# A change to a kernel

A Trainium2 kernel in raw Bass. Each change is traced through the code before it is run; then its result is given, and at the end why.

## The inputs

From the reference program:

~~~python
D_MODEL = 1024
BATCH = 1
SEQ = 2048
DEPTH = 1
N_MIXERS = 2
N_LRU = (DEPTH + N_MIXERS - 1) // N_MIXERS
N_SSD = DEPTH // N_MIXERS
CONV_W = 4
EPS = 1e-6
LRU_WIDTH = D_MODEL
LRU_HEADS = 8
LRU_BLOCK = LRU_WIDTH // LRU_HEADS
LRU_C = 8.0
SSD_D_INNER = 2 * D_MODEL
SSD_HEAD_DIM = 64
SSD_HEADS = SSD_D_INNER // SSD_HEAD_DIM
SSD_GROUPS = 4
SSD_HPG = SSD_HEADS // SSD_GROUPS
SSD_STATE = 128
SSD_CHUNK = 128
SSD_CONV_DIM = SSD_D_INNER + 2 * SSD_GROUPS * SSD_STATE
SSD_IN_DIM = SSD_D_INNER + SSD_CONV_DIM + SSD_HEADS
N_EXPERTS = 16
N_EXPERT_GROUPS = 4
EXPERTS_PER_GROUP = N_EXPERTS // N_EXPERT_GROUPS
TOP_K = 2
D_EXPERT = D_MODEL // 4
kernel_name = "hybrid_rglru_ssd_grouped_moe_adaln"
~~~

The reference program's inputs, by name, type and shape:

~~~text
x: float32 [1, 2048, 1024]
c: float32 [1, 1024]
ada_w: float32 [1, 1024, 6144]
ada_b: float32 [1, 6144]
norm1_g: float32 [1, 1024]
norm2_g: float32 [1, 1024]
lru_w_in: float32 [1, 1024, 2048]
lru_conv_w: float32 [1, 4, 1024]
lru_conv_b: float32 [1, 1024]
lru_wa: float32 [1, 8, 128, 128]
lru_ba: float32 [1, 1024]
lru_wx: float32 [1, 8, 128, 128]
lru_bx: float32 [1, 1024]
lru_lambda: float32 [1, 1024]
lru_w_out: float32 [1, 1024, 1024]
ssd_w_in: float32 [0, 1024, 5152]
ssd_conv_w: float32 [0, 4, 3072]
ssd_conv_b: float32 [0, 3072]
ssd_dt_bias: float32 [0, 32]
ssd_a_log: float32 [0, 32]
ssd_d: float32 [0, 32]
ssd_norm_g: float32 [0, 2048]
ssd_w_out: float32 [0, 2048, 1024]
router_w: float32 [1024, 16]
router_b: float32 [16]
moe_w_gate: float32 [1, 16, 1024, 256]
moe_w_up: float32 [1, 16, 1024, 256]
moe_w_down: float32 [1, 16, 256, 1024]
final_norm_g: float32 [1024]
~~~

## The kernel

This version passes the check below. Parts that the changes do not touch are left out, as marked.

~~~python
import concourse.bass as bass
from concourse import mybir
from contextlib import ExitStack
F32 = mybir.dt.float32
F32R = mybir.dt.float32r
I32 = mybir.dt.int32
ALU = mybir.AluOpType
ACT = mybir.ActivationFunctionType
AX = mybir.AxisListType
ds = bass.ds
P = 128
D = 1024
S = 2048
KD = D // P
NT = S // P
NB = 512
EPS = 1e-6
LRU_C = 8.0
CONV = 4
VROWS = 4 + CONV + 3
HALF = S // 2
E = 16
G = 4
PER = E // G
FE = 256
TOPK = 2
MAXB = S * TOPK // P + E
LEAD = 3
WE = KD * 2 * FE + FE // P * D
SLOTS = E * S
# ... lines 31 to 36 stand in the diff
    assert (n - ramp) % bufs == 0 and ramp % bufs == 0
    def step(s):
        for stage, lag in stages:
            if 0 <= s - lag < n:
                stage(s - lag, (s - lag) % bufs)
    for s in range(ramp):
        step(s)
    with eng.Fori(0, (n - ramp) // bufs) as i:
        for u in range(bufs):
            for stage, lag in stages:
# ... lines 47 to 53 stand in the diff
        def sb(n, s, d=F32):
            at[n] = at32()
            return ctx.enter_context(nc.sbuf_tensor(n, s, d))
        at = {}
        over = lambda n, s, base, skip=0: nc.alloc_sbuf_tensor_at(n, s, F32, offset=at[base] + 4 * skip)
        ps = lambda n, s: ctx.enter_context(nc.psum_tensor(n, s, F32))
        hT_hi, hT_lo = sb("hT_hi", [P, KD, S], F32R), sb("hT_lo", [P, KD, S], F32R)
        ada = over("n_ada", [P, KD, 2 * D], "hT_hi")
        zT = over("n_zT", [P, KD, S], "hT_lo")
        raw = {"x": sb("raw_x", [P, KD, P]), "g": sb("raw_g", [P, KD, P])}
        whi = {"x": sb("wx_hi", [P, KD, P], F32R), "g": sb("wg_hi", [P, KD, P], F32R)}
        wlo = {"x": sb("wx_lo", [P, KD, P], F32R), "g": sb("wg_lo", [P, KD, P], F32R)}
        gw = sb("gate_w", [P, 2, P])
        gwh, gwl = sb("gate_w_hi", [P, 2, P], F32R), sb("gate_w_lo", [P, 2, P], F32R)
        vec, dec = sb("v_cols", [P, VROWS, KD]), sb("decay", [P, 2, KD])
        lam, cb, gb, cw = vec[:, 0], vec[:, 1], vec[:, 2:4], vec[:, 4:4 + CONV]
        shift, scale, norm_g = vec[:, 8], vec[:, 9], vec[:, 10]
        sp_t = sb("sp_t", [P, 6, KD])
        ct, cth = sb("n_c", [P, KD]), sb("n_cth", [P, KD])
        ssq, std, rstd = [sb(n, [P, NT]) for n in ("n_ssq", "n_std", "n_rstd")]
        xu = sb("xu", [P, 2, CONV - 1 + NB])
# ... lines 75 to 91 left out
        raw_in = {"x": sem("raw_x_in"), "g": sem("raw_g_in")}
        c_in, rows_in, ada_in = sem("c_in"), sem("rows_in"), [sem(f"ada_in{k}") for k in range(KD // 2)]
        x_in = [sem(f"x_in{u}") for u in range(len(XT))]
        cth_ready, cond_ready, acc_step = sem("cth_ready"), sem("cond_ready"), sem("acc_step")
        rows_and_sums, vec_ready = sem("rows_and_sums"), sem("vec_ready")
        ssq_ready, std_ready, diag_ready = [sem(n) for n in ("ssq_ready", "std_ready", "diag_ready")]
        turned, zT_ready, v_dve, v_act = sem("turned"), sem("zT_ready"), sem("v_dve"), sem("v_act")
        hi_ready, lo_ready = sem("hi_ready"), sem("lo_ready")
        hi_done = {"x": sem("wx_hi_done"), "g": sem("wg_hi_done")}
        lo_done = {"x": sem("wx_lo_done"), "g": sem("wg_lo_done")}
        gw_in = sem("gw_in")
        s_a, s_b = sem("sp_a"), sem("sp_b")
        gw_hi_done, gw_lo_done, xbh_done, xbl_done = [sem(n) for n in ("gw_hi_done", "gw_lo_done", "xbh_done", "xbl_done")]
        x_mm, g_mm, gate_mm = sem("x_mm"), sem("g_mm"), sem("gate_mm")
        xu_ready, halo_ready, tap0, tap1, tap2, conv = [sem(n) for n in
                                                       ("xu_ready", "halo_ready", "tap0", "tap1", "tap2", "conv")]
        tr_ready, ti_ready, a_ready, sq_ready, m_ready = [sem(n) for n in
                                                          ("tr_ready", "ti_ready", "a_ready", "sq_ready", "m_ready")]
        root_ready, ix_ready, b_ready, scan_ready, carried, gelu, y_ready, y_out = [sem(n) for n in
                          ("root_ready", "ix_ready", "b_ready", "scan_ready", "carried", "gelu", "y_ready", "y_out")]
        stg_in = [sem("stg_in0"), sem("stg_in1")]
# ... lines 113 to 118 stand in the diff
        NH = HALF // NB
        TH = HALF // P
        XR = len(XT)
        block = ctx.enter_context(nc.Block())
        def channels(eng, body):
            body(0, False)
            with eng.Fori(1, KD - 1) as j:
                body(j, False)
            body(KD - 1, True)
        @block.sync
        def _(sp):
            def load_gate(j):
                sp.nop(nofuse=True)
                sp.dma_start(raw["g"][:], w_v[:, :, ds(j * P, P)]).then_inc(raw_in["g"], 16)
            def load_gw(j):
                sp.nop(nofuse=True)
                sp.dma_start(gw[:, 0], io["lru_wa"][0, ds(j, 1)].rearrange("o i q -> (o i) q")).then_inc(gw_in, 16)
                sp.dma_start(gw[:, 1], io["lru_wx"][0, ds(j, 1)].rearrange("o i q -> (o i) q")).then_inc(gw_in, 16)
            def store_y(j, h):
                sp.wait_ge(y_ready, 2 * j + h + 1)
                sp.nop(nofuse=True)
                sp.dma_start(y_v[:, ds(j, 1), h * TH:(h + 1) * TH, :].rearrange("p o t n -> p (o t) n"),
                             M[:].rearrange("p (t n) -> p t n", n=P)).then_inc(y_out, 16)
            def fill_pads(j):
                sp.nop(nofuse=True)
                for i in range(E // KD):
                    for t in slots:
                        sp.dma_start(t[ds(j * (E // KD * S) + i * S, P), :], io["x"][0, 0:P, :]).then_inc(pad_filled, 16)
            def body(j, last):
                if not last:
                    sp.wait_ge(lo_done["x"], j + 1)
                    sp.dma_start(raw["x"][:], w_v[:, :, ds(j * P + (D + P), P)]).then_inc(raw_in["x"], 16)
# ... lines 151 to 160 left out
            assert KD == 4 * D // NB
            def load_bias(m):
                sp.nop(nofuse=True)
                sp.dma_start(mrow[:], io["ada_b"][0:1, ds(m * NB + 2 * D, NB)]).then_inc(bias_in, 16)
            def store_mod(m):
                sp.wait_ge(mrow_ready, m + 1)
                sp.nop(nofuse=True)
                sp.dma_start(mod_dram[0:1, ds(m * NB, NB)], mrow[:]).then_inc(mo, 16)
                sp.wait_ge(mo, m * 16 + 16)
            def load_tile(it):
                if it >= XR:
                    sp.wait_ge(turned, it - XR + 1)
                sp.dma_start(xt[it % XR][:], io["x"][0, it * P:(it + 1) * P, :]).then_inc(x_in[it % XR], 16)
            sp.dma_start(ct[:], io["c"][0].rearrange("(p k) -> p k", k=KD)).then_inc(c_in, 16)
            load_tile(0)
            by_row = lambda a: a.rearrange("(r n) -> r n", n=P)
            rows = [(io[n][0], KD) for n in ("lru_lambda", "lru_conv_b", "lru_ba", "lru_bx")]
            rows += [(io["lru_conv_w"][0].rearrange("w d -> (w d)"), CONV * KD), (io["ada_b"][0, 0:2 * D], 2 * KD),
                     (io["norm1_g"][0], KD)]
            r0 = 0
            for src, n in rows:
                sp.dma_start(vrow[r0:r0 + n, :], by_row(src)).then_inc(rows_in, 16)
                r0 += n
            for it in range(1, XR):
                load_tile(it)
            sp.dma_start(raw["x"][:], w_v[:, :, D:D + P]).then_inc(raw_in["x"], 16)
            load_gate(0)
            load_gw(0)
            load_bias(0)
# ... lines 190 to 195 stand in the diff
            sp.wait_ge(pad_filled, 16 * 2 * E)
        @block.scalar
        def _(act):
            ada_v = io["ada_w"][0].rearrange("(p k) n -> p k n", k=KD)
            for q in range(KD // 2):
                act.dma_start(ada[:, 2 * q:2 * q + 2], ada_v[:, 2 * q:2 * q + 2, 0:2 * D]).then_inc(ada_in[q], 16)
            act.wait_ge(c_in, 16)
            nc.scalar.activation(cth[:], ct[:], ACT.Tanh, scale=0.5).then_inc(cth_ready, 1)
            def convert(br, j):
                act.wait_ge(raw_in[br], 16 * (j + 1))
                nc.scalar.activation(whi[br][:], raw[br][:], ACT.Copy).then_inc(hi_done[br], 1)
            def squares(it):
                act.wait_ge(x_in[it % XR], it // XR * 16 + 16)
                act.wait_ge(ssq_ready, it)
                nc.scalar.activation(junk[:], xt[it % XR][:], ACT.Square, accum_out=ssq[:, it:it + 1]).then_inc(ssq_ready, 1)
                act.wait_ge(ssq_ready, it + 1)
                nc.scalar.activation(std[:, it:it + 1], ssq[:, it:it + 1], ACT.Sqrt, scale=1.0 / D,
                                     bias=cst["eps"][:]).then_inc(std_ready, 1)
            def evacuate(it):
                act.wait_ge(turned, it + 1)
                nc.scalar.activation(zT[:, :, it * P:(it + 1) * P], pt[it % 2][:].rearrange("p (k n) -> p k n", k=KD),
                                     ACT.Copy).then_inc(zT_ready, 1)
            def finish_group(g):
# ... lines 219 to 221 left out
                for m in range(KD // 2):
# ... lines 223 to 226 left out
                    nc.scalar.activation(hT_hi[:, e, toks], zT[:, e, toks], ACT.Copy).then_inc(hi_ready, 1)
                    act.wait_ge(v_act, g * KD // 2 + m + 1)
                    nc.scalar.activation(hT_hi[:, o, toks], zT[:, o, toks], ACT.Copy).then_inc(hi_ready, 1)
            for it in range(4):
                squares(it)
            for it in range(4, 14):
# ... lines 233 to 241 left out
                if it == 8:
                    convert("g", 0)
                    act.wait_ge(gw_in, 32)
                    nc.scalar.activation(gwh[:], gw[:], ACT.Copy).then_inc(gw_hi_done, 1)
                if it == 10:
# ... lines 247 to 249 left out
                    nc.scalar.activation(xu[:, 0, 0:CONV - 1], zero[:], ACT.Copy).then_inc(halo_ready, 1)
# ... lines 251 to 278 left out
            def gelus(hh, first):
                for n in range(NH):
                    act.wait_ge(g_mm, hh * NH + n + 1)
# ... lines 282 to 287 left out
            def branch(j, hh, n, begins, ends):
# ... lines 289 to 292 left out
                nc.scalar.activation(xu[:, n, CONV - 1:], px[n][:], ACT.Copy).then_inc(xu_ready, 1)
# ... lines 294 to 300 left out
            def halo(c, n, ends_channel):
# ... lines 302 to 304 left out
                nc.scalar.activation(xu[:, 1 - n, 0:CONV - 1], tail, ACT.Copy).then_inc(halo_ready, 1)
            def high_xb(c, n):
# ... lines 307 to 309 left out
                nc.scalar.activation(XBh[:], XB[:, n * NB:(n + 1) * NB], ACT.Copy).then_inc(xbh_done, 1)
            def body(j, last):
                begins = not at_least(j, 1)
                for h in range(2):
# ... lines 314 to 317 left out
                    if h == 0 and not begins:
                        act.wait_ge(g_mm, 4 * j)
# ... lines 320 to 322 left out
                    if h == 0 and not begins:
                        act.wait_ge(gw_in, 32 * (j + 1))
                        act.wait_ge(gate_mm, 4 * j)
                        nc.scalar.activation(gwh[:], gw[:], ACT.Copy).then_inc(gw_hi_done, 1)
# ... lines 327 to 359 left out
        def _(dve):
            nc.vector.memset(zero[:], 0.0).then_inc(cond_ready, 1)
            dve.wait_ge(cth_ready, 1)
            nc.vector.scalar_tensor_tensor(cond[:], cth[:], 1.0, ct[:], ALU.add, ALU.mult).then_inc(cond_ready, 1)
            dve.wait_ge(cond_ready, 2)
            nc.vector.tensor_scalar(cond[:], cond[:], 0.5, None, ALU.mult).then_inc(cond_ready, 1)
            dve.wait_ge(cond_ready, 3)
            def weigh(k):
# ... lines 368 to 370 left out
                if k == 0:
                    nc.vector.tensor_scalar(acc[:], ada[:, 0], cond[:, 0:1], None, ALU.mult).then_inc(acc_step, 1)
                else:
                    nc.vector.scalar_tensor_tensor(acc[:], ada[:, k], cond[:, k:k + 1], acc[:], ALU.mult, ALU.add)\
                        .then_inc(acc_step, 1)
            def diagonal(it):
# ... lines 377 to 381 left out
                nc.vector.tensor_scalar(diag[:, it % 2], cst["ident"][:], rstd[:, it:it + 1], None, ALU.mult)\
# ... lines 383 to 390 left out
            def finish_group(g):
# ... lines 392 to 397 left out
                for k in range(KD):
# ... lines 399 to 401 left out
                    nc.vector.tensor_tensor(hT_lo[:, k, toks], zT[:, k, toks], hT_hi[:, k, toks].bitcast(F32),
                                            ALU.subtract).then_inc(lo_ready, 1)
            def low_weights(br, j):
                dve.wait_ge(hi_done[br], j + 1)
                nc.vector.tensor_tensor(wlo[br][:], raw[br][:], whi[br][:].bitcast(F32), ALU.subtract).then_inc(lo_done[br], 1)
            def low_gates(j):
                dve.wait_ge(gw_hi_done, j + 1)
                nc.vector.tensor_tensor(gwl[:], gw[:], gwh[:].bitcast(F32), ALU.subtract).then_inc(gw_lo_done, 1)
# ... lines 410 to 498 left out
            def low_xb(c, n):
# ... lines 500 to 502 left out
                nc.vector.tensor_tensor(XBl[:], XB[:, n * NB:(n + 1) * NB], XBh[:].bitcast(F32), ALU.subtract).then_inc(xbl_done, 1)
# ... lines 504 to 542 left out
        def _(pool):
            ada_v = io["ada_w"][0].rearrange("(p k) n -> p k n", k=KD)
# ... lines 545 to 553 left out
            def body(m, last):
                for k in range(KD):
# ... lines 556 to 558 left out
                    if k == 0:
# ... lines 560 to 562 left out
                        nc.gpsimd.tensor_scalar(macc[:], stg[:, q % 2, k % KH], cond[:, k:k + 1], 0.0, ALU.mult, ALU.add).then_inc(ma, 1)
# ... lines 564 to 566 left out
                    nc.gpsimd.tensor_scalar(mtmp[:], stg[:, q % 2, k % KH], cond[:, k:k + 1], 0.0, ALU.mult, ALU.add).then_inc(mt, 1)
# ... lines 568 to 580 left out
        def _(pe):
# ... lines 582 to 590 left out
            nc.tensor.transpose(pg[0][:, 0:VROWS * KD], vrow[:], cst["ident"][0:VROWS * KD, 0:VROWS * KD]).then_inc(rows_and_sums, 1)
# ... lines 592 to 594 left out
            for b in range(2 * KD):
                last = nc.tensor.matmul(pg[1][:, b:b + 1], acc[:, b * P:(b + 1) * P], cst["ones"][:, 0:1], start=True, stop=True)
# ... lines 597 to 608 left out
            def body(j, last):
# ... lines 610 to 623 left out
                def mod_sum():
# ... lines 625 to 627 left out
                    nc.tensor.matmul(pmod[:], cst["ones"][:], macc[:], start=True, stop=True).then_inc(msum, 1)
                for h in range(2):
                    hh = 2 * j + h
                    if h == 0:
                        pe.wait_ge(lo_done["x"], j + 1)
                    for n in range(NH):
                        if at_least(j, 1) or h:
                            pe.wait_ge(xu_ready, hh * NH + n - 1)
                        project("x", px[n], (h * NH + n) * NB, not at_least(j, 1)).then_inc(x_mm, 1)
                        if h == 0 and not at_least(j, 1):
                            turn(12 + 2 * n)
                            turn(13 + 2 * n)
                    if h == 1:
                        if not at_least(j, 1):
                            pe.wait_ge(zT_ready, NT)
                        mod_sum()
                    if h == 0:
                        pe.wait_ge(lo_done["g"], j + 1)
                    for n in range(NH):
                        if at_least(j, 1) or h:
                            pe.wait_ge(gelu, hh * NH + n - 1)
                        project("g", pg[n], (h * NH + n) * NB).then_inc(g_mm, 1)
                        gates(h, n)
            channels(pe, body)
DOWN = KD * 2 * FE
NQ = 4
QAT = (0, 3 * 2 * FE, 6 * 2 * FE, DOWN, WE)
QLOADS = (2, 2, 2, 1)
def expert_at(i):
    return i % G * PER + i // G
def load_quarter(sp, io, w, raws, i, q):
    raw, arrived = raws[q][:], w["in"][q]
    src = lambda t: io[t][0, expert_at(i)].rearrange("(k p) f -> p k f", p=P)
    if q == NQ - 1:
        sp.dma_start(raw.rearrange("p (k n) -> p k n", n=D), src("moe_w_down")).then_inc(arrived, 16)
    else:
        ks = slice(QAT[q] // (2 * FE), QAT[q + 1] // (2 * FE))
        dst = raw.rearrange("p (k a f) -> p k a f", a=2, f=FE)
        sp.dma_start(dst[:, :, 0], src("moe_w_gate")[:, ks]).then_inc(arrived, 16)
        sp.dma_start(dst[:, :, 1], src("moe_w_up")[:, ks]).then_inc(arrived, 16)
def out_and_route(nc, ctx, sem, cst, io, dr, tab, w, g2row):
    if True:
        sb = lambda n, s, d=F32: ctx.enter_context(nc.sbuf_tensor(n, s, d))
        ps = lambda n, s: ctx.enter_context(nc.psum_tensor(n, s, F32))
        wo_hi, wo_lo, yh, yl = w["wo_hi"], w["wo_lo"], w["yh"], w["yl"]
        at = -(-nc.sbuf_base // 32) * 32
# ... lines 674 to 679 stand in the diff
        yt = sb("b_yt", [P, 2, D])
        ssq, var, root0, part, rstd = [sb(n, [P, 2]) for n in ("b_ssq", "b_var", "b_root0", "b_part", "b_rstd")]
        nhalf = sb("b_nhalf", [P, 1])
        rw, rwm = sb("router_w", [P, KD, E]), sb("router_wm", [P, KD, E])
        rb, shw, lconst = sb("router_b", [P, E]), sb("shift_w", [P, E]), sb("logit_const", [P, E])
        cols = sb("mod_cols", [P, 3, KD])
        fill = x2[:, RING - 1].bitcast(I32).rearrange("p (r c) -> p r c", c=4)
        fillf = sb("rec_fill_f", [P, 2])
        GT = 2
        lg, prob, work, work2, oh1, oh2, mask, place = [sb(n, [P, GT, E]) for n in
                                                        ("lg", "prob", "work", "work2", "oh1", "oh2", "mask", "place")]
        mx, m1, m2, vm = [sb(n, [P, GT]) for n in ("d_mx", "d_m1", "d_m2", "d_vm")]
        gs, gq = sb("d_gs", [P, GT, G]), sb("d_gq", [P, GT, G])
        larger, smaller = sb("larger", [P, GT * G, 2]), sb("smaller", [P, GT * G, 2])
        posf, later = sb("posf", [P, TOPK, GT]), sb("later", [P, TOPK, GT])
        pos, first_pos = sb("pos", [P, TOPK, NT], I32), sb("first_pos", [P, NT], I32)
        rec = sb("rec", [P, TOPK, NT, 4], I32)
        token = sb("token", [P, TOPK, NT])
        below, rank_w = sb("below", [P, P]), sb("rank_w", [P, E])
        base, origin, thresh = sb("base", [P, E]), sb("origin", [P, E]), sb("thresh", [P, E])
        nblk, ends, ones_e, span, limit, limit_step = [sb(n, [P, E]) for n in
                                                       ("nblk", "ends", "ones_e", "span", "limit", "limit_step")]
        cmp = sb("cmp", [P, E, E])
        block_no, ones_b = sb("block_no", [P, MAXB]), sb("ones_b", [P, MAXB])
        first, sole, second, flag = [sb(n, [P, MAXB]) for n in ("d_first", "d_sole", "d_second", "d_flag")]
        cmpb, rows3 = [yt[:, u, 0:MAXB * E].rearrange("p (b e) -> p b e", e=E) for u in range(2)]
        eb, par, rowf = sb("eb", [P, MAXB]), sb("par", [P, MAXB]), sb("rowf", [P, MAXB])
        po = [ps("po0", [P, D]), ps("po1", [P, D])]
        pt = ps("b_pt", [P, D])
        pl, prank = ps("pl", [P, NB]), ps("prank", [P, 2, NB // 2])
        w["psum"] = {"gu": pl, "tp": pt, "pa": prank[:].rearrange("p a b -> p (a b)"), "pd": po[0], "last_pd": po[1]}
        consts, cleared, fill_set = sem("d_consts"), sem("d_cleared"), sem("fill_set")
# ... lines 712 to 718 stand in the diff
        sent = [sem(f"b_sent{r}") for r in range(RING)]
        sent_x, tabled = sem("b_sent_x"), sem("tabled")
        w.update(sent=sent, sent_x=sent_x, tabled=tabled)
        yhi, ylo, mm, gated, resid = sem("b_yhi"), sem("b_ylo"), sem("b_mm"), sem("b_gated"), sem("b_resid")
        sqd, root_step, rooted, scaled, shifted = sem("b_sq"), sem("b_root_step"), sem("b_rooted"), sem("b_scaled"), sem("b_shifted")
        turned, hT_ready, routed, logit = sem("b_turned"), sem("b_hT_s"), sem("b_routed"), sem("b_logit")
        last_shifted = sem("b_last_shifted")
        cols_ready, shw_sum = sem("cols_ready"), sem("shw_sum")
        exp_in, exp_out, mask_ready, ranked, placed = [sem(n) for n in
                                                       ("exp_in", "exp_out", "mask_ready", "ranked", "placed")]
        dve_done = sem("d_step")
        w_v = io["lru_w_out"][0].rearrange("(k p) n -> k p n", p=P)
        y_v = dr["y"].rearrange("t p j n -> t p (j n)")
        wide = lambda a, k: a.unsqueeze(2).to_broadcast([a.shape[0], a.shape[1], k])
        row = lambda a, k: a.unsqueeze(1).to_broadcast([P, k, a.shape[-1]])
        def out_sync(sp):
            def load_y(it):
                if it >= 2:
                    sp.wait_ge(ylo, it - 1)
                sp.dma_start(yt[:, it % 2], y_v[it]).then_inc(y_in[it % 2], 16)
            def load_x(it):
                if it >= RING:
                    sp.wait_ge(sent[it % RING], 80)
                elif it == RING - 1:
# ... lines 743 to 749 stand in the diff
            sp.dma_start(g1row[:], dr["mod"][0, 0:D].partition_broadcast(P)).then_inc(g1_in, 16)
            with nc.allow_non_contiguous_dma(reason="small vectors by channel"):
                for i, src in enumerate((dr["mod"][0, D:2 * D], dr["mod"][0, 2 * D:3 * D], io["norm2_g"][0])):
                    sp.dma_start(cols[:, i], src.rearrange("(k p) -> p k", p=P), allow_slow_non_contiguous=True)\
                        .then_inc(cols_in, 16)
            sp.dma_start(rw[:], io["router_w"].rearrange("(k p) e -> p k e", p=P)).then_inc(cols_in, 16)
            sp.dma_start(rb[:], io["router_b"].partition_broadcast(P)).then_inc(cols_in, 16)
            load_x(1)
            for dst, q in ((sh2, 1), (sc2, 2), (g2row, 3)):
                sp.dma_start(dst[:], dr["mod"][0, q * D:(q + 1) * D].partition_broadcast(P)).then_inc(rows_in, 16)
            sp.dma_start(gain[:], io["norm2_g"][0].partition_broadcast(P)).then_inc(rows_in, 16)
            sp.wait_ge(fill_set, 2)
            sp.dma_start(dr["rec"].rearrange("(p r) c -> p r c", p=P), fill).then_inc(filled, 16)
            for it in range(2, NT):
                load_y(it)
                load_x(it)
            for q in range(2):
                load_quarter(sp, io, w, w["raw"], 0, q)
            sp.wait_ge(mm, NT)
            for q in range(2, NQ):
                load_quarter(sp, io, w, w["raw"], 0, q)
        def out_scalar(act):
            def high(it):
                u = it % 2
                act.wait_ge(y_in[u], it // 2 * 16 + 16)
                if it >= 2:
                    act.wait_ge(mm, it - 1)
                nc.scalar.activation(yh[u][:], yt[:, u], ACT.Copy).then_inc(yhi, 1)
            def squares(it):
                act.wait_ge(resid, it + 1)
                if it >= 2:
                    act.wait_ge(rooted, it - 1)
                nc.scalar.activation(gy[:], x2[:, it % RING], ACT.Square, scale=1.0 / 32,
                                     accum_out=ssq[:, it % 2:it % 2 + 1]).then_inc(sqd, 1)
            def evacuate(it):
                act.wait_ge(turned, it + 1)
                if it >= 1:
                    act.wait_ge(routed, it)
                else:
                    act.wait_ge(cols_ready, 5)
                nc.scalar.activation(hT[:], pt[:], ACT.Copy).then_inc(hT_ready, 1)
            def exponent(g):
                act.wait_ge(exp_in, g + 1)
                nc.scalar.activation(prob[:], work[:], ACT.Exp).then_inc(exp_out, 1)
            def high_w(q):
# ... lines 795 to 802 stand in the diff
            for s in range(1, NT + 1):
                if s + 1 < NT:
                    high(s + 1)
                if s == NT:
                    act.wait_ge(mm, NT)
                    high_w(0)
                    high_w(1)
                squares(s - 1)
                if 3 <= s < NT - 2 and s % 2 == 1:
                    exponent((s - 3) // 2)
                evacuate(s - 1)
                if s == NT - 2:
                    exponent(s // 2 - 1)
            exponent(NT // 2 - 1)
            for q in range(2, NQ):
                high_w(q)
        def out_vector(dve):
            n = [0]
            v = nc.vector
            def done(ins):
                n[0] += 1
                ins.then_inc(dve_done, 1)
                dve.wait_ge(dve_done, n[0])
            def low(it):
# ... lines 827 to 830 left out
                v.tensor_tensor(yl[u][:], yt[:, u], yh[u][:].bitcast(F32), ALU.subtract).then_inc(ylo, 1)
            def gate(it):
# ... lines 833 to 840 left out
                v.tensor_tensor(x2[:, it % RING], gy[:], x2[:, it % RING], ALU.add).then_inc(resid, 1)
# ... lines 842 to 847 left out
            def scale(it):
# ... lines 849 to 852 left out
                v.scalar_tensor_tensor(hn[:, r], x2[:, r], rstd[:, it % 2:it % 2 + 1], sc2[:], ALU.mult, ALU.mult)\
# ... lines 854 to 860 left out
            def softmax_in(g):
                done(v.tensor_reduce(mx[:], lg[:], AX.X, ALU.max))
                v.tensor_tensor(work[:], lg[:], wide(mx[:], E), ALU.subtract).then_inc(exp_in, 1)
            at = lambda a: a.rearrange("p t (g m) -> p t m g", m=PER)
            by_place = lambda a: a.rearrange("p t (m g) -> p t m g", g=G)
            def choose(g):
# ... lines 867 to 886 left out
                v.tensor_tensor(by_place(mask[:]), at(oh1[:]), at(oh2[:]), ALU.add).then_inc(mask_ready, 1)
# ... lines 888 to 890 left out
                for c, m in enumerate((m1, m2)):
                    done(v.scalar_tensor_tensor(gate_f[:, c, g * GT:(g + 1) * GT, 2], m[:], 0.5, vm[:],
                                                ALU.mult, ALU.mult))
            def assign(g):
                tiles = slice(g * GT, (g + 1) * GT)
                dve.wait_ge(ranked, g + 1)
                for t in range(GT):
                    done(v.tensor_tensor(place[:, t], prank[:, 0, t * E:(t + 1) * E], base[:], ALU.add))
                    done(v.tensor_tensor(base[:], prank[:, 1, t * E:(t + 1) * E], base[:], ALU.add))
                for c, oh in enumerate((oh1, oh2)):
                    done(v.tensor_tensor(by_place(work2[:]), by_place(place[:]), at(oh[:]), ALU.mult))
                    done(v.tensor_reduce(posf[:, c], work2[:], AX.X, ALU.add))
                for c in range(TOPK):
                    done(v.tensor_tensor(later[:, c], posf[:, c], posf[:, 1 - c], ALU.is_gt))
                done(v.tensor_copy(pos[:, :, tiles], posf[:]))
                done(v.tensor_tensor(first_pos[:, tiles], posf[:, 0], posf[:, 1], ALU.min))
                for c in range(TOPK):
                    done(v.scalar_tensor_tensor(rec[:, c, tiles, 0], later[:, c], float(SKIP), posf[:, 1 - c],
                                                ALU.mult, ALU.add))
                v.scalar_tensor_tensor(rec[:, :, tiles, 1], later[:], -float(SKIP), token[:, :, tiles],
                                       ALU.mult, ALU.add).then_inc(placed, 1)
            low(0)
            for k in range(KD):
                dve.wait_ge(wo_h, k + 1)
                v.tensor_tensor(wo_lo[:, k], wr[:, k], wo_hi[:, k].bitcast(F32), ALU.subtract).then_inc(wo_l, 1)
            low(1)
            dve.wait_ge(cols_in, 16 * 5)
            v.scalar_tensor_tensor(cols[:, 1], cols[:, 1], 1.0, cols[:, 2], ALU.add, ALU.mult).then_inc(cols_ready, 1)
            v.tensor_tensor(rwm[:], rw[:], wide(cols[:, 0], E), ALU.mult).then_inc(cols_ready, 1)
            dve.wait_ge(cols_ready, 2)
            v.tensor_reduce(shw[:], rwm[:].rearrange("p k e -> p e k"), AX.X, ALU.add).then_inc(cols_ready, 1)
            dve.wait_ge(cols_ready, 3)
            v.tensor_tensor(rwm[:], rw[:], wide(cols[:, 1], E), ALU.mult).then_inc(cols_ready, 1)
            dve.wait_ge(rows_in, 16 * 4)
            v.scalar_tensor_tensor(sc2[:], sc2[:], 1.0, gain[:], ALU.add, ALU.mult).then_inc(cols_ready, 1)
            dve.wait_ge(cols_ready, 5)
            dve.wait_ge(consts, CONSTS)
            def low_w(q):
                dve.wait_ge(w["hi_done"], q + 1)
                wcols = slice(QAT[q], QAT[q + 1])
                v.tensor_tensor(w["lo"][:, wcols], w["raw"][q][:], w["hi"][:, wcols].bitcast(F32),
                                ALU.subtract).then_inc(w["lo_done"][q % 2], 1)
            dve.wait_ge(shw_sum, 1)
            done(v.tensor_tensor(lconst[:], prank[:, 0, 0:E], rb[:], ALU.add))
            for s in range(1, NT):
                gate(s - 1)
                if 2 <= s < NT - 1:
                    logits(s - 2)
                if 3 <= s < NT - 2 and s % 2 == 1:
# ... lines 940 to 966 left out
            done(v.tensor_tensor(limit_step[:, 0:E - 1], limit[:, 1:E], limit[:, 0:E - 1], ALU.subtract))
            done(v.tensor_tensor(base[:], base[:], origin[:], ALU.subtract))
# ... lines 969 to 985 left out
            done(v.tensor_tensor(first[:, 1:], eb[:, 1:], eb[:, 0:MAXB - 1], ALU.subtract))
# ... lines 987 to 1000 left out
        def out_gpsimd(pool):
# ... lines 1002 to 1044 left out
            def send_rec(it):
                for c in range(TOPK):
                    pool.indirect_dma_start(dr["rec"], rows(pos[:, c, it:it + 1]), rec[:, c, it], None)\
                        .then_inc(sent[it % RING] if it < NT - 2 else sent_x, 16)
            def send_h(it):
                for c in range(TOPK):
                    pool.indirect_dma_start(dr["h"], rows(pos[:, c, it:it + 1]), hn[:, it % RING], None).then_inc(sent[it % RING], 16)
            def send_x2(it, done):
                pool.indirect_dma_start(dr["x2"], rows(first_pos[:, it:it + 1]), x2[:, it % RING], None).then_inc(done, 16)
# ... lines 1054 to 1081 left out
        def out_tensor(pe):
            def main(it, half, ks):
                u = it % 2
                for k in ks:
                    for h in (range(2) if half is None else (half,)):
                        tok, hcols = slice(k * P, (k + 1) * P), slice(h * NB, (h + 1) * NB)
                        if half is None:
                            pe.wait_ge(wo_l, k + 1)
                        nc.tensor.matmul(po[u][:, hcols], yh[u][:, tok], wo_hi[:, k, hcols], start=(k == 0), stop=False)
                        nc.tensor.matmul(po[u][:, hcols], yh[u][:, tok], wo_lo[:, k, hcols], start=False, stop=False)
                        last = nc.tensor.matmul(po[u][:, hcols], yl[u][:, tok], wo_hi[:, k, hcols], start=False, stop=(k == KD - 1))
                return last
            def turn(it):
# ... lines 1095 to 1097 left out
                for k in range(KD):
                    last = nc.tensor.transpose(pt[:, k * P:(k + 1) * P], x2[:, it % RING, k * P:(k + 1) * P], cst["ident"][:])
# ... lines 1100 to 1107 left out
            def rank(g):
# ... lines 1109 to 1111 left out
                nc.tensor.matmul(prank[:, 1, 0:GT * E], cst["ones"][:], m2d, start=True, stop=True).then_inc(ranked, 1)
# ... lines 1113 to 1116 left out
            nc.tensor.matmul(prank[:, 0, 0:E], cst["ones"][:], shw[:], start=True, stop=True).then_inc(shw_sum, 1)
# ... lines 1118 to 1135 left out
def experts(nc, ctx, sem, cst, io, tab, w, dr, g2row, out):
    if True:
        sb = lambda n, s, d=F32: ctx.enter_context(nc.sbuf_tensor(n, s, d))
        over = w["over"]
        raw0 = w["raw"]
        raw1 = raw0[0:2] + [over(f"w_raw{q}_1", [P, QAT[q + 1] - QAT[q]], 0, F32, QAT[q] - QAT[2]) for q in (2, 3)]
# ... lines 1142 to 1174 left out
        def expert_sync(sp):
            all_sent(sp)
            for q in range(2):
                sp.wait_ge(w["lo_done"][q % 2], 1)
                load_quarter(sp, io, w, raw1, 1, q)
            for q in range(2, NQ):
                sp.wait_ge(w["hi_done"], q + 1)
                load_quarter(sp, io, w, raw1, 1, q)
            sp.dma_start(fg[:], io["final_norm_g"].partition_broadcast(P)).then_inc(fg_in, 16)
            for e in range(2, E):
                for q in range(NQ):
                    if q < NQ - 1:
                        sp.wait_ge(w["lo_done"][q % 2], (2 * e - 1, e, 2 * e)[q])
                    else:
                        sp.wait_ge(w["hi_done"], NQ * e)
                    load_quarter(sp, io, w, raw1, e, q)
# ... lines 1191 to 1197 left out
        def low_w(dve, word):
            dues, e, off, before = word
            with dve.If(dues[0] == 1):
                for q in range(NQ - 1):
                    dve.wait_ge(w["hi_done"], NQ * e + (q + 1))
                    dve.nop(nofuse=True)
                    cols = ds(off + QAT[q], QAT[q + 1] - QAT[q])
                    nc.vector.tensor_tensor(w["lo"][:, cols], raw1[q][:], w["hi"][:, cols].bitcast(F32),
                                            ALU.subtract).then_inc(w["lo_done"][q % 2], 1)
        def expert_gpsimd(pool):
            rows = lambda t: bass.IndirectOffsetOnAxis(ap=t[:], axis=0)
            def scatter_acc(b):
# ... lines 1210 to 1212 left out
                pool.indirect_dma_start(dr["x2"], rows(idx_a), ab, None, bounds_check=SLOTS - 1, oob_is_err=False)\
# ... lines 1214 to 1275 left out
        def expert_scalar(act):
# ... lines 1277 to 1279 left out
            def load_h(b, row0=None):
                if isinstance(b, int) and b == 0:
                    act.dma_start(xg[:], dr["h"][0:P, :]).then_inc(gathered, 16)
# ... lines 1283 to 1285 left out
                act.dma_start(xg[:], dr["h"][ds(row0, P), :]).then_inc(gathered, 16)
                if not (isinstance(b, int) and b < LEAD):
                    act.nop(nofuse=True)
                    act.dma_start(recs[:, ds(b, 1)].rearrange("p o c -> p (o c)"), dr["rec"][ds(row0, P), :])\
                        .then_inc(gathered, 16)
            def load_rec(b, row0):
                act.nop(nofuse=True)
                act.dma_start(recs[:, b], dr["rec"][ds(row0, P), :]).then_inc(rec_in, 16)
            def load_x(b, row0=None):
                if isinstance(b, int) and b == 0:
                    act.dma_start(xa[:], dr["x2"][0:P, :]).then_inc(xa_in, 16)
# ... lines 1297 to 1302 left out
                act.dma_start(xa[:], dr["x2"][ds(row0, P), :]).then_inc(xa_in, 16)
            def load_last_x(b, row0):
                act.nop(nofuse=True)
                act.dma_start(last_xa[:], dr["x2"][ds(row0, P), :]).then_inc(last_xa_in, 16)
# ... lines 1307 to 1311 left out
            def high_x(b, row0=None):
# ... lines 1313 to 1315 left out
                for h in range(2):
                    cols = slice(h * HX, (h + 1) * HX)
                    nc.scalar.activation(xh[:, cols], tp[:, cols], ACT.Copy).then_inc(xh_ready, 1)
            def high_a(b):
                act.wait_ge(av_turned, b + 1)
                nc.scalar.activation(ah[:], pa[:, 0:FE], ACT.Copy).then_inc(ah_ready, 1)
            def high_w(b, first=False):
                dues, e, off, before = convert_word(act, b)
                for part in range(2):
                    with act.If(dues[part] == 1):
                        if not first:
                            act.wait_ge(d_mm, before)
                        for q in ((0, 1, 2), (3,))[part]:
                            act.wait_ge(w["in"][q], (e + 1) * (16 * QLOADS[q]))
                            act.nop(nofuse=True)
                            dst = (w["hi"][:, ds(off + QAT[q], QAT[q + 1] - QAT[q])] if q < NQ - 1 else
                                   w["dn"][:, ds((e & 1) * (WE - DOWN), WE - DOWN)])
                            nc.scalar.activation(dst, raw1[q][:], ACT.Copy).then_inc(w["hi_done"], 1)
            def scale_row(b, first=False):
# ... lines 1335 to 1338 left out
                nc.scalar.activation(obs[:], ab, ACT.Copy, scale=rstd[:]).then_inc(scaled_row, 1)
# ... lines 1340 to 1397 left out
        def expert_vector(dve):
            def low_first(q):
                dve.wait_ge(w["hi_done"], q + 1)
                wcols = slice(QAT[q], QAT[q + 1])
                nc.vector.tensor_tensor(w["lo"][:, wcols], raw0[q][:], w["hi"][:, wcols].bitcast(F32),
                                        ALU.subtract).then_inc(w["lo_done"][q % 2], 1)
# ... lines 1404 to 1412 left out
            def low_x(b):
                for h in range(2):
                    cols = slice(h * HX, (h + 1) * HX)
                    dve.wait_ge(xh_ready, 2 * b + h + 1)
                    nc.vector.tensor_tensor(xl[:, cols], tp[:, cols], xh[:, cols].bitcast(F32), ALU.subtract)\
# ... lines 1418 to 1438 left out
            dve.wait_ge(w["hi_done"], NQ)
# ... lines 1440 to 1471 left out
        def expert_tensor(pe):
            def turn(b):
# ... lines 1474 to 1477 left out
                for k in range(KD):
                    last = nc.tensor.transpose(tp[:, k * P:(k + 1) * P], xg[:, k * P:(k + 1) * P], cst["ident"][:])
# ... lines 1480 to 1485 left out
            def gate_up(b, first=False, turn_before=False):
# ... lines 1487 to 1489 left out
                for k in range(KD):
                    if k * 2 * FE in QAT:
                        q = QAT.index(k * 2 * FE)
# ... lines 1493 to 1503 left out
            def turn_act(b):
                pe.wait_ge(av_ready, b + 1)
                for k in range(KF):
                    last = nc.tensor.transpose(pa[:, k * P:(k + 1) * P], av[:, k * P:(k + 1) * P], cst["ident"][:])
                last.then_inc(av_turned, 1)
            def down(b, first=False, last_block=False):
                e, off = expert_of(b, first, WE - DOWN)
                pe.wait_ge(w["hi_done"], (e + 1) * NQ)
# ... lines 1512 to 1538 left out
        return expert_sync, expert_scalar, expert_vector, expert_gpsimd, expert_tensor
def build(nc, io, out):
    ctx = ExitStack()
    with ctx:
        sb = lambda n, s, d=F32: ctx.enter_context(nc.sbuf_tensor(n, s, d))
        sem = lambda n: ctx.enter_context(nc.semaphore(n))
        cst = {"ident": sb("ident", [P, P]), "ones": sb("ones", [P, P]), "eps": sb("eps", [P, 1])}
        cond = sb("cond", [P, KD])
        y_dram = nc.dram_tensor("y_scratch", (NT, P, KD, P), F32, kind="Internal").ap()
        mod_dram = nc.dram_tensor("mod_scratch", (1, 4 * D), F32, kind="Internal").ap()
        dr = {"y": y_dram, "mod": mod_dram,
              "rec": nc.dram_tensor("rec_scratch", (SLOTS, 4), I32, kind="Internal").ap(),
              "h": nc.dram_tensor("hn2_slots", (SLOTS, D), F32, kind="Internal").ap(),
              "x2": nc.dram_tensor("x2_slots", (SLOTS, D), F32, kind="Internal").ap()}
        made, cleared = sem("const_made"), sem("ident_cleared")
        with nc.Block() as block:
            @block.gpsimd
            def _(pool):
                nc.gpsimd.memset(cst["ident"][:], 0.0).then_inc(cleared, 1)
                nc.gpsimd.memset(cst["ones"][:], 1.0).then_inc(made, 1)
                nc.gpsimd.memset(cst["eps"][:], EPS).then_inc(made, 1)
                pool.wait_ge(cleared, 1)
# ... lines 1561 to 1573 stand in the diff
            w[n] = sb("w_" + n, [P, 2 * (DOWN if n == "hi" else WE)], F32R)
            if n == "hi":
                w["dn"] = sb("w_dn", [P, 2 * (WE - DOWN)])
            over = lambda name, shape, start, d=F32R: nc.alloc_sbuf_tensor_at(name, shape, d, offset=at + 4 * start)
            w["wo_" + n] = over("wo_" + n, [P, KD, D], 0)
            w["y" + n[0]] = [over(f"b_y{n[0]}{u}", [P, D], (KD + u) * D) for u in range(2)]
            if n == "lo":
                w["raw"] += [over(f"w_raw{q}_0", [P, QAT[q + 1] - QAT[q]], DOWN + QAT[q] - QAT[2], F32) for q in (2, 3)]
            for i, name in enumerate(("gy", "hT") if n == "hi" else ("g1row", "sh2")):
                w[name] = over("b_" + name, [P, D], (KD + 2 + i) * D, F32)
        route = out_and_route(nc, ctx, sem, cst, io, dr, tab, w, g2row)
        moe = experts(nc, ctx, sem, cst, io, tab, w, dr, g2row, out)
        with nc.Block() as block:
            @block.sync
            def _(sp):
                route[0](sp)
                moe[0](sp)
            @block.scalar
            def _(act):
                route[1](act)
                moe[1](act)
# ... lines 1595 to 1606 left out
_INS = ["x", "c", "ada_w", "ada_b", "norm1_g", "norm2_g", "lru_w_in", "lru_conv_w", "lru_conv_b", "lru_wa", "lru_ba",
        "lru_wx", "lru_bx", "lru_lambda", "lru_w_out", "router_w", "router_b", "moe_w_gate", "moe_w_up", "moe_w_down",
        "final_norm_g"]
def kernel(**inputs):
# ... lines 1611 to 1615 left out
    arrays, io = {}, {}
    for name in _INS:
        a = _np.ascontiguousarray(inputs[name])
        arrays[f"in_{name}_dram"] = a
        io[name] = nc.dram_tensor(f"in_{name}_dram", a.shape, _mybir.dt.from_np(a.dtype), kind="ExternalInput").ap()
    out = nc.dram_tensor("out_0_dram", (1, S, D), _mybir.dt.float32, kind="ExternalOutput").ap()
    build(nc, io, out)
    r = _run(nc, [arrays], core_ids=[0])
    return r.results[0]["out_0_dram"]
~~~

## The check

Each version is built for the chip and then run in the instruction-level simulator with its race detector on. The run must end, and the outputs must be finite and agree with the reference within bounds. A version can fail by a data race, a semaphore race, a deadlock, NaN or inf, wrong values, a read of memory that it has not written, or a refusal by the build. The simulator fills memory that was never written with NaN and refuses most reads of bytes that still belong to an earlier tile.

## Change 1, to the kernel above

~~~diff
--- before.py
+++ after.py
@@ -31,6 +31,7 @@
 LESS = 3
 SKIP = 1 << 17
 RING = 8
+RING_AT, EARLY = 132928, 6
 def at_least(it, k):
     return not isinstance(it, int) or it >= k
 def pipelined(eng, n, ramp, stages, bufs=2):
@@ -47,7 +48,7 @@
                 stage(bufs * i + (ramp + u - lag), (u - lag) % bufs)
     for s in range(n, n + max(lag for _, lag in stages)):
         step(s)
-def norm_and_lru(nc, sem, cst, io, cond, y_dram, mod_dram, slots):
+def norm_and_lru(nc, sem, cst, io, cond, y_dram, mod_dram, slots, wr_in):
     ctx = ExitStack()
     with ctx:
         at32 = lambda: -(-nc.sbuf_base // 32) * 32
@@ -113,6 +114,7 @@
         mt, ma, mo = sem("mod_tmp"), sem("mod_acc"), sem("mod_out")
         msum, bias_in, mrow_ready = sem("mod_sum"), sem("mod_bias_in"), sem("mod_row_ready")
         pad_filled = sem("pad_filled")
+        wr = nc.alloc_sbuf_tensor_at("w_out_raw", [P, EARLY, D], F32, offset=RING_AT)
         w_v = io["lru_w_in"][0].rearrange("(k p) n -> p k n", p=P)
         OFF = {"g": 0, "x": D}
         y_v = y_dram.rearrange("t p j n -> p j t n")
@@ -190,6 +192,10 @@
             for it in range(XR, NT):
                 load_tile(it)
             channels(sp, body)
+            wo_v = io["lru_w_out"][0].rearrange("(k p) n -> k p n", p=P)
+            sp.wait_ge(g_mm, 4 * KD)
+            for k in range(EARLY):
+                sp.dma_start(wr[:, k], wo_v[k]).then_inc(wr_in[k // 2], 16)
             store_y(KD - 1, 1)
             store_mod(KD - 1)
             sp.wait_ge(y_out, 16 * 2 * KD)
@@ -674,6 +680,7 @@
         ring = sb("b_ring", [P, RING, D])
         wr = hn = ring
         x2 = sb("x2", [P, RING, D])
+        assert at == RING_AT, at
         w["over"] = lambda name, shape, slot, d=F32, skip=0: nc.alloc_sbuf_tensor_at(name, shape, d, offset=at + 4 * (slot * D + skip))
         g1row, sh2, gy, hT = w["g1row"], w["sh2"], w["gy"], w["hT"]
         gain, sc2 = hT, sb("sc2", [P, D])
@@ -712,7 +719,7 @@
         CONSTS = 12
         w.update(nhalf=nhalf, consts=consts, CONSTS=CONSTS)
         filled, g1_in, rows_in, cols_in = sem("rec_filled"), sem("g1_in"), sem("b_rows_in"), sem("b_cols_in")
-        wr_in = [sem(f"wr_in{k}") for k in range(KD // 2)]
+        wr_in = w["wr_in"]
         wo_h, wo_l = sem("wo_h"), sem("wo_l")
         y_in = [sem("by_in0"), sem("by_in1")]
         x_in = [sem(f"bx_in{u}") for u in range(RING // 2)]
@@ -743,7 +750,7 @@
                     sp.wait_ge(filled, 16)
                 sp.dma_start(x2[:, it % RING], io["x"][0, it * P:(it + 1) * P, :]).then_inc(x_in[it % (RING // 2)], 16)
             load_y(0)
-            for k in range(KD):
+            for k in range(EARLY, KD):
                 sp.dma_start(wr[:, k], w_v[k]).then_inc(wr_in[k // 2], 16)
             load_x(0)
             load_y(1)
@@ -795,8 +802,9 @@
                 act.wait_ge(w["in"][q], 16 * QLOADS[q])
                 dst = w["hi"][:, QAT[q]:QAT[q + 1]] if q < NQ - 1 else w["dn"][:, 0:WE - DOWN]
                 nc.scalar.activation(dst, w["raw"][q][:], ACT.Copy).then_inc(w["hi_done"], 1)
-            high(0)
             for k in range(KD):
+                if k == 3:
+                    high(0)
                 act.wait_ge(wr_in[k // 2], 32)
                 nc.scalar.activation(wo_hi[:, k], wr[:, k], ACT.Copy).then_inc(wo_h, 1)
             high(1)
@@ -1561,13 +1569,14 @@
                 nc.gpsimd.affine_select(out=cst["ident"][:], in_=cst["ident"][:], compare_op=ALU.not_equal, fill=1.0,
                                         base=0, pattern=[[-1, P]], channel_multiplier=1).then_inc(made, 1)
                 pool.wait_ge(made, 3)
-        norm_and_lru(nc, sem, cst, io, cond, y_dram, mod_dram, (dr["h"], dr["x2"]))
+        wr_in = [sem(f"wr_in{k}") for k in range(KD // 2)]
+        norm_and_lru(nc, sem, cst, io, cond, y_dram, mod_dram, (dr["h"], dr["x2"]), wr_in)
         g2row = sb("g2row", [P, D])
         tab = {"blocks_less": sb("t_blocks_less", [P, 1], I32)}
         for n in ("expert", "convert"):
             tab[n] = sb("t_" + n, [P, MAXB], I32)
         tab["row0"] = sb("t_row0", [P, MAXB + 1], I32)
-        w = {"raw": [sb(f"w_raw{q}", [P, QAT[q + 1] - QAT[q]]) for q in range(2)], "in": [sem(f"raw_in{q}") for q in range(NQ)],
+        w = {"wr_in": wr_in, "raw": [sb(f"w_raw{q}", [P, QAT[q + 1] - QAT[q]]) for q in range(2)], "in": [sem(f"raw_in{q}") for q in range(NQ)],
              "hi_done": sem("w_hi_done"), "lo_done": [sem("w_lo_done0"), sem("w_lo_done1")]}
         for n in ("hi", "lo"):
             at = -(-nc.sbuf_base // 32) * 32
~~~

### Trace

1. The hunks, in order.
- Constants: `RING_AT, EARLY = 132928, 6`, a byte offset in SBUF and a slice count.
- `norm_and_lru` gains the parameter `wr_in`.
- New SBUF tensor `wr` ("w_out_raw"), shape [128, 6, 1024] fp32, placed at byte 132928 inside the LRU phase.
- LRU sync queue: after `channels(sp, body)`, a wait `g_mm >= 32`, then six DMAs of `lru_w_out` slices 0..5 into `wr[:, k]`, each adding 16 to `wr_in[k // 2]`.
- `out_and_route`: `assert at == RING_AT`.
- `wr_in` now comes from `w["wr_in"]`.
- `out_sync` loads only slices 6 and 7 into `wr = ring`.
- `out_scalar`: `high(0)` moves from before the conversion loop to before trip k = 3.
- `build`: the four `wr_in` semaphores are made before the LRU phase and passed to both phases.

2. Does the assert hold? `at` is the base after `cst`, `cond`, `g2row`, `tab`, the raw quarters and the `w_*` tensors. Bytes per partition: ident 512, ones 512, eps 4 (to 32), cond 32: 1088. g2row 4096. blocks_less 4 (to 32). MAXB = 32 + 16 = 48, so 192 + 192 + 196 (to 224). QAT = (0, 1536, 3072, 4096, 6144): two raw quarters of 6144 each. w_hi 2·4096·4 = 32768, w_dn 2·2048·4 = 16384, w_lo 2·6144·4 = 49152. The sum is 1088 + 4096 + 640 + 12288 + 98304 = 116416. Adding the 16384-byte descriptor scratch gives 132800, which is 128 short of 132928. The starting value of `nc.sbuf_base` and the padding per tensor are not printed, so the last 128 bytes cannot be settled. The constant is consistent with a base near 16512, and no refusal follows from the printed lines.

3. Which LRU-phase bytes does the new `wr` cover? It spans 132928 to 132928 + 24576 = 157504. With the base of step 2 the LRU allocations start near 16512 + 1088 = 17600. `hT_hi` is 8·2048·4 = 65536 bytes, 17600 to 83136. `hT_lo` runs from 83136 to 148672. `raw_x` follows to 152768, `raw_g` to 156864, and `wx_hi` to 160960. So `wr` lies over the tail of `hT_lo` (k = 6 in part and k = 7), `raw_x`, `raw_g` and the first 640 bytes of `wx_hi`. A base 128 bytes lower gives the same four tensors. `wg_hi`, `gw`, `M`, `mrow` and the rest lie above and are untouched.

4. Are the PE readers of those bytes finished? `hT_lo` and `whi["x"]` are read by `project`. Per channel j the PE runs, for h = 0 and 1, two x projections and then two g projections, and each g projection does `.then_inc(g_mm, 1)`. That is 4 per channel and 32 after j = 7, matching `4 * KD`; the passing waits `g_mm, 4 * j` use the same count. j = 0 gives 1..4, j = 3 gives 13..16, j = 7 gives 29..32. The Trainium skill, "PSUM — Partial Sum Buffer", states that matmuls start and complete in program order. The increment to 32 sits on the last g projection, so every x and g projection has completed. After it only `gates(1, 1)` runs. Its body is left out; the gate operands `gwh`, `gwl`, `XBh`, `XBl` are allocated above 157504. The body of `project` is also left out, but its return value carries the increment.

5. Are the ACT and DVE readers of `raw_x` and `raw_g` finished? For j = 7, `convert` reads `raw[br]` and raises `hi_done[br]` to 8. `low_weights` waits `hi_done[br], j + 1`, reads `raw[br]` and `whi[br]`, and raises `lo_done[br]` to 8. The PE waits `lo_done["x"], j + 1` and `lo_done["g"], j + 1` at h = 0 of j = 7, before the projections that bring `g_mm` to 32. The chain ACT → DVE → PE → SP orders them, and the raw DMAs precede `convert` through `raw_in[br]`. The earlier users of the `hT_lo` bytes, `zT` and its writers, lie before `lo_ready`, which feeds projections in channel 0; those waits are left out and unchanged.

6. Can `sp.wait_ge(g_mm, 32)` hang? It sits before `store_y(KD - 1, 1)` and `store_mod(KD - 1)`. The PE needs `xu_ready`, `gelu`, `mod_sum` for j = 7 to reach 32. `store_y(7, 1)` itself waits `y_ready >= 16`, which needs the last GELU and so `g_mm = 32` already. `store_mod(7)` only drains `mrow` after `msum` reaches 8; the PE's `mod_sum` at j = 7 depends on earlier rows, issued inside `channels`. No increment toward 32 depends on a later SP instruction.

7. Semaphore counts. `wr_in[0]`, `[1]`, `[2]` each receive two DMAs (k = 0,1; 2,3; 4,5), ending at 32. `wr_in[3]` receives k = 6, 7 from `out_sync`, also 32. Every wait is `wr_in[k // 2], 32`, the full total, so partial engine completions cannot meet it. The semaphores are made on `build`'s `ctx` through `sem`, as all LRU semaphores are, and no printed line clears them. The count of semaphores is unchanged.

8. The DMAs are not waited for inside the LRU block. Who else touches 132928..157504 before the wait? In the second phase those bytes are `b_ring` slots 0..5. The new SP loads go to slots 6 and 7; `x2` starts 32768 bytes higher. ACT reads `wr[:, k]` after `wr_in[k // 2] >= 32`, DVE reads it after `wo_h >= k + 1`, and `hn` writes come after `resid`, downstream of all `wo_l`. Each access is behind the completed DMA.

9. Who writes the bytes under the reading name? Slots 0..5 are written as "w_out_raw" and read as "b_ring", allocated afterwards by `sb`. Nothing writes them as "b_ring" before `activation(wo_hi[:, k], wr[:, k], ...)`. The layouts agree: slot k at 132928 + 4096·k in both, given the assert. The bytes hold the right weights. The check refuses bytes that still belong to an earlier tile, and whether a fixed-address tensor of another name counts as such is simulator behaviour that the Trainium skill does not say. This suspicion stays open as a possible G.

10. The moved `high(0)`. It waits `y_in[0] >= 16`, from `load_y(0)`, the first SP load. DVE runs `low(0)` first and waits for it (lines left out); ACT's trips k = 0..2 wait only on `wr_in`, so no cycle arises. `yhi` still counts 1 then 2. Its neighbours write `wo_hi[:, 2]` and `wo_hi[:, 3]`, disjoint from `yh[0]` at word 8·1024. ACT's earlier writes to `wo_hi` overlay LRU bytes and come after the block boundary, as `high(0)` did.

11. Weighing. The overwrite of `hT_lo`, `raw_x`, `raw_g` and `wx_hi` is the riskiest new access that the code decides, and `sp.wait_ge(g_mm, 4 * KD)` closes it. The counts and the order on ACT hold. Two possibilities remain unproven: a refusal of the "b_ring" read of bytes written under another name, and a miss on the assert. Neither is certain from the printed lines, so the forecast is a pass, with G the likeliest failure.

Verdict before the run: it passes the check (chance of passing: 64 in 100).

### Result

The version read memory that it had not written, or went out of bounds.

~~~text
RuntimeError: Attempt to read data for sbuf tensor b_ring (id: 78) accessed memory that's potentially conflicting with
  - w_out_raw_82 (line 117, 
~~~

## Trying a fix

Step 9 named this fault: slots 0..5 are written as `w_out_raw` (line 117) and read as `b_ring` (id 78). The message is cut after "line 117,". The repair must let ACT and DVE read the weights through the handle that wrote them, so `norm_and_lru` returns it.

~~~diff
--- before.py
+++ after.py
@@ -115,5 +115,5 @@
         msum, bias_in, mrow_ready = sem("mod_sum"), sem("mod_bias_in"), sem("mod_row_ready")
         pad_filled = sem("pad_filled")
-        wr = nc.alloc_sbuf_tensor_at("w_out_raw", [P, EARLY, D], F32, offset=RING_AT)
+        wr = nc.alloc_sbuf_tensor_at("w_out_raw", [P, KD, D], F32, offset=RING_AT)
         w_v = io["lru_w_in"][0].rearrange("(k p) n -> p k n", p=P)
         OFF = {"g": 0, "x": D}
@@ -656,4 +656,5 @@
                         gates(h, n)
             channels(pe, body)
+    return wr
 DOWN = KD * 2 * FE
 NQ = 4
@@ -679,5 +680,5 @@
         at = -(-nc.sbuf_base // 32) * 32
         ring = sb("b_ring", [P, RING, D])
-        wr = hn = ring
+        wr, hn = w["wr"], ring
         x2 = sb("x2", [P, RING, D])
         assert at == RING_AT, at
@@ -1571,5 +1572,5 @@
                 pool.wait_ge(made, 3)
         wr_in = [sem(f"wr_in{k}") for k in range(KD // 2)]
-        norm_and_lru(nc, sem, cst, io, cond, y_dram, mod_dram, (dr["h"], dr["x2"]), wr_in)
+        wr = norm_and_lru(nc, sem, cst, io, cond, y_dram, mod_dram, (dr["h"], dr["x2"]), wr_in)
         g2row = sb("g2row", [P, D])
         tab = {"blocks_less": sb("t_blocks_less", [P, 1], I32)}
@@ -1577,5 +1578,5 @@
             tab[n] = sb("t_" + n, [P, MAXB], I32)
         tab["row0"] = sb("t_row0", [P, MAXB + 1], I32)
-        w = {"wr_in": wr_in, "raw": [sb(f"w_raw{q}", [P, QAT[q + 1] - QAT[q]]) for q in range(2)], "in": [sem(f"raw_in{q}") for q in range(NQ)],
+        w = {"wr": wr, "wr_in": wr_in, "raw": [sb(f"w_raw{q}", [P, QAT[q + 1] - QAT[q]]) for q in range(2)], "in": [sem(f"raw_in{q}") for q in range(NQ)],
              "hi_done": sem("w_hi_done"), "lo_done": [sem("w_lo_done0"), sem("w_lo_done1")]}
         for n in ("hi", "lo"):
~~~

All eight slices are now written and read through `w_out_raw`; `hn` later overwrites the same bytes as `b_ring` and is read under that name. The handle grows to 32768 bytes, the size of the ring, but the LRU phase still writes six slots only. The counts stay at 32. What remains is a use of `wr` or `ring` in a left-out line, or a race the first fault hid. A pass is likely. Chance of passing: 82 in 100.

The patched version passed the check.

The run confirms that the weights are accepted when written and read through `w_out_raw`; the patched version was not run on a chip. The patch only quiets the check: addresses, waits and data are as before, and the early loads and the moved `high(0)` stay. Nothing of the change is given up. The printed readers of the raw slices, one on ACT and one on DVE, both take the new handle.

## Why change 1 failed

The deciding rule comes from the check and the message: most reads, under a new name, of bytes last written as another tensor are refused. The first such read is likely `activation(wo_hi[:, k], wr[:, k], ACT.Copy)` at k = 0; the message names no instruction in what is printed. The same reads stand in the passing kernel, where `for k in range(KD)` loaded all eight slots through `b_ring` first.

By the code only the checker objects (not run on a chip): `assert at == RING_AT` puts slot k at 132928 + 4096·k under both names, and `wr_in[k // 2], 32` is the full count of two DMAs. The Trainium skill, "DMA: Bandwidth & Descriptors", says that data has landed once the full increment has arrived.

The trace in hindsight. Step 9 found the cause: "Nothing writes them as "b_ring" before" the ACT read. It then left the matter open as simulator behaviour, and step 11 ranked it as not "certain from the printed lines". The assumption was that matching addresses and correct data might satisfy the check. The check's stated rule refuses most reads of bytes that still belong to an earlier tile, and `range(EARLY, KD)` beside an unchanged `wr = hn = ring` shows that slots 0..5 meet it on every schedule. The refusal that the trace calls G should therefore have been the forecast.

The other open doubt, a miss on the assert, did not occur, since the build went through; the patched version keeps the assert. The sums in steps 2 and 3 (116416, 132800, 157504, 640) and the counts of 32 recount correctly. Steps 3 and 4 place `M`, `mrow`, `XBh` and `XBl` above 157504 although their allocations are not printed; that was unverified.

To carry over. When a load moves into an earlier phase through a fixed-address tensor laid over a later allocation, check for each slice that every read before the bytes are written again goes through the tensor that wrote them. If it does not, forecast the simulator's refusal, which takes in most such reads, even though addresses and waits are right.
